# A change to a kernel

A Trainium2 kernel in Tile. Each change is traced through the code before it is run; then its result is given, and at the end why.

## The inputs

From the reference program:

~~~python
D_MODEL = 1024
BATCH = 1
SEQ = 256
DEPTH = 2
N_MIXERS = 2
N_A_LAYERS = (DEPTH + 1) // 2
N_B_LAYERS = DEPTH // 2
EPS = 1e-6
D_FF = ((8 * D_MODEL // 3 + 127) // 128) * 128
A_DK = 128
A_DV = 128
A_HEADS = D_MODEL // A_DK
A_CONV = 4
A_CHUNK = 64
B_HD = 64
B_HEADS = D_MODEL // B_HD
B_KV_HEADS = 4
B_WINDOW = 128
B_BLOCK = 128
DEPTH_2 = 1
HEAD_DIM = 64
ATTN_Q_HEADS = D_MODEL // (2 * HEAD_DIM)
ATTN_KV_HEADS = ATTN_Q_HEADS // 4
ATTN_GROUP = ATTN_Q_HEADS // ATTN_KV_HEADS
ATTN_WIDTH = ATTN_Q_HEADS * HEAD_DIM
KV_WIDTH = ATTN_KV_HEADS * HEAD_DIM
WINDOW = 128
BLOCK = 128
ROPE_THETA = 500000.0
ROT_DIM = HEAD_DIM // 4
RWKV_HEADS = D_MODEL // (2 * HEAD_DIM)
RWKV_WIDTH = RWKV_HEADS * HEAD_DIM
DECAY_RANK = 64
ICLR_RANK = 64
GATE_RANK = 128
N_BRANCH = 2
D_FF_2 = 4 * D_MODEL
PLE_DIM = 256
NORM_EPS = 1e-6
GN_EPS = 64e-5
O_Q = 0
O_K = O_Q + ATTN_WIDTH
O_V = O_K + KV_WIDTH
O_RWKV = O_V + KV_WIDTH
O_GATE = O_RWKV + RWKV_COLS
_drawn_inputs = setup_inputs
def setup_inputs(seed=0):
    out = dict(first_inputs(seed))
    for name, value in second_inputs(seed + 1).items():
        if name != "x":
            out[name + "_2"] = value
    return out
def setup_inputs(seed=0):
    import zlib
    import numpy as np
    out = dict(_drawn_inputs(seed))
    spreads = {}
    factors = {'ffn1_norm': 3.741,
     'ffn2_norm': 4.946,
     'a_out_norm': 4.998,
     'b_sinks': 8.577,
     'q_norm_2': 8.0,
     'k_norm_2': 8.0,
     'sink_2': 8.0,
     'w2_2': 4.435,
     'k_k_2': 4.038,
     'k_a_2': 3.266,
     'lnx_w_2': 3.857,
     'lnx_b_2': 8.0,
     'norm_ple_2': 26.328,
     'b_b_in': 6.519,
     'b_b_out': 6.877}
    for name, (base, spread) in spreads.items():
        noise = np.random.default_rng([zlib.crc32(name.encode()), seed]).standard_normal(out[name].shape)
        drawn = base * np.exp(spread * noise) if base else spread * noise
        out[name] = __import__('jax').numpy.asarray(drawn.astype(out[name].dtype))
    for name, factor in factors.items():
        out[name] = (out[name] * factor).astype(out[name].dtype)
    return out
~~~

## The kernel

This version passes the check below. Parts that the changes do not touch are left out, as marked.

~~~python
from contextlib import ExitStack
import numpy as np
import concourse.bass as bass
import concourse.tile as tile
from concourse import mybir
F32 = mybir.dt.float32
F32R = mybir.dt.float32r
AF = mybir.ActivationFunctionType
ALU = mybir.AluOpType
PSUM = bass.MemoryType.PSUM
P = 128
D = 1024
KT = D // P
NFF = 22
EPS = 1e-6
NEG = -1e30
VEC_COLS = {}
def _vec_layout():
    at = 0
    for name, n in (
        ("ffn1_0", 8), ("ffn1_1", 8), ("mix_0", 8), ("mix_1", 8), ("ffn2_0", 8), ("ffn2_1", 8),
        ("norm_mix", 8), ("norm_ffn", 8), ("norm_ple", 8), ("conv", 96), ("b_qk", 10),
        ("mu", 14), ("a0", 8), ("k_k", 4), ("k_a", 4), ("r_k", 8), ("final", 8),
    ):
        VEC_COLS[name] = (at, n)
        at += n
    return at
VEC_N = _vec_layout()
ROW_COLS = {}
def _row_layout():
    at = 0
    for name, n in (
        ("final", 1024), ("b_out", 1024), ("b_v", 256), ("out_norm", 128), ("dt", 8), ("A_log", 8),
        ("sinks_b", 16), ("sink_2", 8), ("w0", 1024),
        ("lnx_w", 512), ("lnx_b", 512), ("qk_norm", 640),
    ):
        ROW_COLS[name] = (at, n)
        at += n
    return at
ROW_N = _row_layout()
# ... lines 41 to 78 left out
        at = 0
# ... lines 80 to 84 left out
CONSTS, CONST_COLS = _consts()
def program(tc, a, out, stages=None):
    with ExitStack() as ctx:
        _program(ctx, tc, a, out, stages)
def _program(ctx, tc, a, out, stages):
    nc = tc.nc
    def on(name):
        return stages is None or name in stages
    cpool = ctx.enter_context(tc.tile_pool(name="const", bufs=1))
    wpool = ctx.enter_context(tc.tile_pool(name="weights", bufs=1))
    hpool = ctx.enter_context(tc.tile_pool(name="acts", bufs=1))
    psA = ctx.enter_context(tc.tile_pool(name="psA", bufs=4, space=PSUM))
    psB = ctx.enter_context(tc.tile_pool(name="psB", bufs=4, space=PSUM))
    def bank(pool=None):
        pool = pool or psB
        return pool.tile([P, 512], F32, tag="A" if pool is psA else "B", name="bank")
    x = [[cpool.tile([P, 512], F32, tag=f"x{h}{n}", name=f"x{h}{n}") for n in range(2)] for h in range(2)]
# ... lines 102 to 105 left out
    def consts(pool, group):
        v = a["c_" + group]
        cst[group] = pool.tile(list(v.shape), F32, tag="c_" + group, name="c_" + group)
        nc.sync.dma_start(cst[group], v)
    consts(cpool, "base")
    vec = cpool.tile([P, VEC_N], F32, tag="vec", name="vec")
    nc.sync.dma_start(vec, a["vec"])
    def C(name):
        g, o, n = CONST_COLS[name]
        return cst[g][:, o:o + n]
    def V(name):
        o, n = VEC_COLS[name]
        return vec[:, o:o + n]
    def load_row(pool, name, tag=None):
        o, n = ROW_COLS[name]
        t = pool.tile([P, n], F32, tag=tag or "row_" + name, name="row_" + name)
        nc.sync.dma_start(t, a["rows"][0, o:o + n].partition_broadcast(P))
        return t
    ident, ones = C("ident"), C("ones")
    mhalf = cpool.tile([P, 16], F32, tag="mhalf", name="mhalf")
    nc.vector.memset(mhalf, -0.5)
    def weights(ap):
        n = ap.shape[-1]
        raw = wpool.tile([P, n], F32, tag="raw", bufs=4, name="raw")
        nc.sync.dma_start(raw, ap)
        hi = wpool.tile([P, n], F32R, tag="wh", bufs=5, name="wh")
        lo = wpool.tile([P, n], F32R, tag="wl", bufs=5, name="wl")
        nc.scalar.copy(hi, raw)
        nc.vector.tensor_tensor(lo, raw, hi.bitcast(F32), ALU.subtract)
        return hi, lo
    def mm3(o, l, r, start, stop, **kw):
        nc.tensor.matmul(o, l[0], r[0], start=start, stop=False, **kw)
        nc.tensor.matmul(o, l[0], r[1], start=False, stop=False, **kw)
        nc.tensor.matmul(o, l[1], r[0], start=False, stop=stop, **kw)
    def mm(o, lhsT, rhs, start=True, stop=True, **kw):
        nc.tensor.matmul(o, lhsT, rhs, start=start, stop=stop, **kw)
    def rsqrt(o, in_, n):
        nc.gpsimd.tensor_tensor(o, in_, mhalf[:, :n], ALU.pow)
    def split_act(src, n, tag="aT", bufs=3):
        hi = hpool.tile([P, n], F32R, tag=tag + "h", bufs=bufs, name="ah")
        lo = hpool.tile([P, n], F32R, tag=tag + "l", bufs=bufs, name="al")
        nc.scalar.copy(hi, src)
        nc.vector.tensor_tensor(lo, src, hi.bitcast(F32), ALU.subtract)
        return hi, lo
    def norm_T(wn):
        hT = []
        for kp in range(KT // 2):
            ps = bank()
            for q in range(2):
                k = 2 * kp + q
                for h in range(2):
                    c = k % 4
                    nc.tensor.transpose(ps[:, q * 256 + h * P:q * 256 + (h + 1) * P],
                                        x[h][k // 4][:, c * P:(c + 1) * P], ident)
            for q in range(2):
                k = 2 * kp + q
                hi = hpool.tile([P, 256], F32R, tag="hTh", bufs=8, name="hTh")
                lo = hpool.tile([P, 256], F32R, tag="hTl", bufs=8, name="hTl")
                src = ps[:, q * 256:(q + 1) * 256]
                nc.scalar.activation(hi, src, AF.Copy, scale=wn[:, k:k + 1])
                nc.vector.scalar_tensor_tensor(lo, src, wn[:, k:k + 1], hi.bitcast(F32), ALU.mult, ALU.subtract)
                hT.append((hi, lo))
        return hT
    def norm_stats():
        st = hpool.tile([P, 8], F32, tag="nstat", bufs=2, name="nstat")
        for n in range(2):
            for h in range(2):
                junk = hpool.tile([P, 512], F32, tag="junk", bufs=1, name="junk")
                nc.scalar.activation(junk, x[h][n], AF.Square, accum_out=st[:, n * 2 + h:n * 2 + h + 1])
        nc.vector.tensor_tensor(st[:, 4:6], st[:, 0:2], st[:, 2:4], ALU.add)
        nc.vector.tensor_scalar(st[:, 4:6], st[:, 4:6], 1.0 / D, EPS, ALU.mult, ALU.add)
        rstd = hpool.tile([P, 2], F32, tag="rstd", bufs=2, name="rstd")
        rsqrt(rstd, st[:, 4:6], 2)
        return rstd
    def across(rstd):
        ps = bank()
        for h in range(2):
            dg = hpool.tile([P, P], F32, tag="dg", bufs=2, name="dg")
            nc.vector.tensor_scalar(dg, ident, rstd[:, h:h + 1], None, ALU.mult)
            mm(ps[:, h * P:(h + 1) * P], ones, dg)
        rb = hpool.tile([P, 256], F32, tag="rb", bufs=2, name="rb")
        nc.scalar.copy(rb, ps[:, :256])
        return rb
    def norm(wn):
        hT = norm_T(wn)
        rstd = norm_stats()
        return hT, rstd, across(rstd)
    def token_major(hT, blocks, n, pool=None):
        accs = [bank(pool) for _ in range(2)]
        per = 1024 // n
        for i, ap in enumerate(blocks):
            w = weights(ap)
            for q in range(per):
                k = per * i + q
                for h in range(2):
                    mm3(accs[h][:, :n], [t[:, h * P:(h + 1) * P] for t in hT[k]],
                        [t[:, q * n:(q + 1) * n] for t in w], k == 0, k == len(hT) - 1)
        return accs
    def channel_major(hT, ap, pool=None):
        w = weights(ap)
        ps = bank(pool)[:, :256]
        for k in range(KT):
            mm3(ps, [t[:, k * P:(k + 1) * P] for t in w], hT[k], k == 0, k == KT - 1)
        return ps
    class Residual:
        def __init__(self, total, scale=None, hold=3):
            self.acc = [[bank(psA) for _ in range(2)] for _ in range(2)]
            self.total, self.scale, self.hold = total, scale, hold
            self.i, self.held = 0, []
        def _mms(self, i, aT, w, n):
            for h in range(2):
                mm3(self.acc[h][n], [t[:, h * P:(h + 1) * P] for t in aT],
                    [t[:, n * 512:(n + 1) * 512] for t in w], i == 0, i == self.total - 1)
        def add(self, aT, w):
            i = self.i
            self.i += 1
            if i < self.total - self.hold:
                for n in range(2):
                    self._mms(i, aT, w, n)
                return
            self.held.append((i, aT, w))
            if self.i == self.total:
                for n in range(2):
                    for e in self.held:
                        self._mms(*e, n)
                    for h in range(2):
                        if self.scale is None:
                            nc.vector.tensor_tensor(x[h][n], self.acc[h][n], x[h][n], ALU.add)
                        else:
                            sc = self.scale if isinstance(self.scale, float) else self.scale[:, h:h + 1]
                            nc.vector.scalar_tensor_tensor(x[h][n], self.acc[h][n], sc, x[h][n], ALU.mult, ALU.add)
    def ffn(w, wn):
        hT, rstd, rb = norm(wn)
        half = hpool.tile([P, 2], F32, tag="half", bufs=2, name="half")
        nc.vector.tensor_scalar(half, rstd, 0.5, None, ALU.mult)
        res = Residual(NFF, half)
        pend = None
        for j in range(NFF):
            g, u, d = (weights(w[j, :, i * 1024:(i + 1) * 1024]) for i in range(3))
            ps = bank()
            for k in range(KT):
                for i, t in enumerate((g, u)):
                    mm3(ps[:, i * 256:(i + 1) * 256], [z[:, k * P:(k + 1) * P] for z in t], hT[k],
                        k == 0 and i == 0, k == KT - 1, skip_group_check=True)
            gs = hpool.tile([P, 256], F32, tag="gs", bufs=2, name="gs")
            nc.vector.tensor_tensor(gs, ps[:, 0:256], rb, ALU.mult)
            nc.scalar.activation(gs, gs, AF.Silu)
            av = hpool.tile([P, 256], F32, tag="av", bufs=2, name="av")
            nc.vector.tensor_tensor(av, ps[:, 256:512], gs, ALU.mult)
            if pend:
                res.add(*pend)
            pend = (split_act(av, 256), d)
        res.add(*pend)
    def tri_inverse(pool, L, nu, masks, sign, transposed):
        def bc(m):
            return m.unsqueeze(1).to_broadcast([P, nu, P])
        def t4(tag, bufs=2):
            return pool.tile([P, nu, P], F32, tag=tag, bufs=bufs, name=tag)
        def flat(ps):
            return ps[:, :nu * P].rearrange("p (u s) -> p u s", u=nu)
        op = ALU.subtract if sign > 0 else ALU.add
        X, Y = t4("X", 2 if transposed else 4), t4("Y", 3 if transposed else 2)
        Lm = t4("Lm")
        nc.vector.tensor_tensor(Lm, L, bc(masks[0]), ALU.mult)
        nc.vector.tensor_tensor(X, bc(ident), Lm, op)
        ps = bank()
        for u in range(nu):
            nc.tensor.transpose(ps[:, u * P:(u + 1) * P], Lm[:, u], ident)
        nc.vector.tensor_tensor(Y, bc(ident), flat(ps), op)
        for l in range(1, len(masks)):
            last = l == len(masks) - 1
            Lm = t4("Lm")
            nc.vector.tensor_tensor(Lm, L, bc(masks[l]), ALU.mult)
# ... lines 279 to 281 left out
            T = t4("T")
            nc.scalar.copy(T, flat(ps))
            psx = psy = None
            if transposed or not last:
                psy = bank()
                for u in range(nu):
                    mm(psy[:, u * P:(u + 1) * P], X[:, u], T[:, u])
            if not transposed or not last:
                psx = bank()
                for u in range(nu):
                    mm(psx[:, u * P:(u + 1) * P], T[:, u], X[:, u])
            for M, ps in ((X, psx), (Y, psy)):
                if ps is not None:
                    nc.vector.tensor_tensor(M, M, flat(ps), op)
        return Y if transposed else X
    def deltanet():
        H = 8
        SC = P ** -0.5
        hT, rstd, rb = norm(V("mix_0"))
        with tc.tile_pool(name="delta", bufs=1) as dp:
            def tl(shape, tag, bufs=1, dt=F32):
                return dp.tile([P] + list(shape), dt, tag=tag, bufs=bufs, name=tag)
            def col(tag):
                return tl([2, H], "c_" + tag)
            def flat(t):
                return t.rearrange("p c h -> p (c h)")
            consts(dp, "delta")
            onw, dt, alog = (load_row(dp, n) for n in ("out_norm", "dt", "A_log"))
            wba = tl([KT * 16], "wba")
            nc.sync.dma_start(wba, a["a_w_ba"])
            wbah, wbal = tl([KT * 16], "wbah", dt=F32R), tl([KT * 16], "wbal", dt=F32R)
            nc.scalar.copy(wbah, wba)
            nc.vector.tensor_tensor(wbal, wba, wbah.bitcast(F32), ALU.subtract)
            hrstd = tl([2], "hrstd")
            nc.vector.tensor_scalar(hrstd, rstd, 0.5, None, ALU.mult)
            ps = bank()
            for k in range(KT):
                mm3(ps[:16, :256], [t[:, k * 16:(k + 1) * 16] for t in (wbah, wbal)], hT[k], k == 0, k == KT - 1)
            baT = dp.tile([16, 256], F32, tag="baT", name="baT")
            nc.scalar.copy(baT, ps[:16, :256])
            ps = bank()
            for c in range(2):
                nc.tensor.transpose(ps[:, c * 16:(c + 1) * 16], baT[:, c * P:(c + 1) * P], ident[:16, :16])
            ba = tl([2, 16], "ba")
            for c in range(2):
                nc.vector.tensor_scalar(ba[:, c], ps[:, c * 16:(c + 1) * 16], rstd[:, c:c + 1], None, ALU.mult)
            beta, e, g, z = (col(n) for n in ("beta", "e", "g", "z"))
            nc.scalar.activation(beta, ba[:, :, 0:8], AF.Tanh, scale=0.5)
            nc.vector.tensor_scalar(beta, beta, 0.5, 0.5, ALU.mult, ALU.add)
            nc.vector.tensor_tensor(z, ba[:, :, 8:16], dt.unsqueeze(1).to_broadcast([P, 2, H]), ALU.add)
            nc.vector.scalar_tensor_tensor(e, z, -1.0, z, ALU.mult, ALU.min)
            nc.scalar.activation(e, e, AF.Exp)
            nc.scalar.activation(alog, alog, AF.Exp)
            nc.scalar.activation(e, e, AF.Ln, bias=ones[:, 0:1])
            nc.vector.scalar_tensor_tensor(z, z, 0.0, e, ALU.max, ALU.add)
            nc.vector.scalar_tensor_tensor(g, z, -1.0, alog.unsqueeze(1).to_broadcast([P, 2, H]), ALU.mult, ALU.mult)
            ps = bank()
            mm(ps[:, 0:16], C("tri"), flat(g))
# ... lines 340 to 343 left out
            nc.vector.tensor_tensor(flat(kd), ps[:, 16:32], flat(G), ALU.subtract)
            nc.scalar.activation(kd, kd, AF.Exp)
            nc.scalar.activation(eG, G, AF.Exp)
            conv = V("conv").rearrange("p (t j) -> p t j", j=4)
            v3 = lambda y: y.rearrange("p (c t) -> p c t", c=2)
            vu = lambda y: y.rearrange("p (u t) -> p u t", t=P)
            pairs = []
            def decays(pr):
                gt = tl([2, 2, P], "gt")
                nc.vector.tensor_tensor(gt, C("tri").unsqueeze(1).unsqueeze(1).to_broadcast([P, 2, 2, P]),
                                        g[:, :, 2 * pr:2 * pr + 2].unsqueeze(3).to_broadcast([P, 2, 2, P]), ALU.mult)
                ps = bank()
                mm(ps, ones, gt.rearrange("p c h t -> p (c h t)"))
                GA, GL = tl([4, P], "GA", 2), tl([4, P], "GL", 2)
                for dst, m, bias, scale in ((GA, "maskA", nG, 1.0), (GL, "maskL", G, -1.0)):
                    gm = tl([4, P], "gm", 2)
                    nc.vector.tensor_tensor(gm, vu(ps), C(m).unsqueeze(1).to_broadcast([P, 4, P]), ALU.add)
                    for u in range(4):
                        h = 2 * pr + u % 2
                        nc.scalar.activation(dst[:, u], gm[:, u], AF.Exp, bias=bias[:, u // 2, h:h + 1], scale=scale)
                return GA, GL
            def project(h, i, dst):
                ps = channel_major(hT, a["a_w_qkv"][h, i], psA)
                xp = tl([260], "xp", 2)
                nc.vector.memset(xp[:, 0:3], 0.0)
                nc.vector.tensor_tensor(xp[:, 3:259], ps, rb, ALU.mult)
                acc = tl([256], "cacc", 2)
                cw = conv[:, i * 8 + h]
                nc.scalar.activation(acc, xp[:, 0:256], AF.Copy, scale=cw[:, 0:1])
                for j in range(1, 4):
                    nc.vector.scalar_tensor_tensor(acc, xp[:, j:j + 256], cw[:, j:j + 1], acc, ALU.mult, ALU.add)
                th = tl([256], "th", 2)
                nc.scalar.activation(th, acc, AF.Tanh, scale=0.5)
                nc.vector.scalar_tensor_tensor(dst, v3(th), 1.0, v3(acc), ALU.add, ALU.mult)
            for pr in range(4):
                GA, GL = decays(pr)
                KQ = tl([2, 2, 2, P], "KQ", 2)
# ... lines 381 to 383 left out
                for hh in range(2):
# ... lines 385 to 414 left out
                    for c in range(2):
                        nc.vector.scalar_tensor_tensor(L4[:, 2 * c + hh], pk4[:, c, 0], b2[:, c, hh:hh + 1],
                                                       GL[:, 2 * c + hh], ALU.mult, ALU.mult)
                    hv = lambda t: t.rearrange("p (c e) s -> p c e s", c=2)[:, :, hh]
                    nc.vector.tensor_tensor(hv(AT), pk4[:, :, 1], hv(GA), ALU.mult)
                Y = tri_inverse(dp, L4, 4, [C(f"lev{l}") for l in range(7)], 1, True)
                U = tl([4, P], "U", 2)
                O = tl([4, P], "O", 4)
                cs4 = tl([2, 2], "cs4", 4)
                pairs.append((O, cs4))
                ps = bank()
                for hh in range(2):
# ... lines 427 to 440 left out
                for hh in range(2):
                    nc.scalar.activation(qs[:, hh], ps1[:, 256 + hh * P:256 + (hh + 1) * P], AF.Copy,
                                         scale=eG[:, 1, 2 * pr + hh:2 * pr + hh + 1])
                ps2 = bank()
                for hh in range(2):
                    mm(ps2[:, hh * P:(hh + 1) * P], Y[:, 2 + hh], R[:, 2 + hh])
                nc.scalar.copy(U[:, 2:4], vu(ps2[:, 0:256]))
                po = bank()
                for u in range(4):
                    mm(po[:, u * P:(u + 1) * P], AT[:, u], U[:, u])
                nc.scalar.copy(O[:, 0:2], vu(po[:, 0:256]))
                nc.vector.tensor_tensor(O[:, 2:4], vu(po[:, 256:512]), qs, ALU.add)
                ssq, m4 = tl([2, 2], "ssq", 2), tl([2, 2], "m4", 2)
                for u in range(4):
                    junk = tl([P], "junk2")
                    nc.scalar.activation(junk, O[:, u], AF.Square, accum_out=ssq[:, u // 2, u % 2:u % 2 + 1])
                rqp = rq[:, :, 2 * pr:2 * pr + 2]
                nc.vector.tensor_tensor(m4, rqp, rqp, ALU.mult)
                nc.vector.tensor_tensor(m4, m4, ssq, ALU.mult)
                nc.vector.tensor_scalar(m4, m4, 1.0 / P, EPS, ALU.mult, ALU.add)
                rsqrt(flat(m4), flat(m4), 4)
                nc.vector.scalar_tensor_tensor(cs4, m4, 0.5, rqp, ALU.mult, ALU.mult)
            res = Residual(KT)
            for n in range(2):
                accs = token_major(hT, [a["a_w_z"][n, i] for i in range(4)], 512)
                zs = [tl([4, P], t, 2) for t in ("GA", "GL")]
                for h in range(2):
                    tz, zr = tl([4, P], "gm", 2), tl([4, P], "gm", 2)
                    nc.scalar.activation(tz, vu(accs[h]), AF.Tanh, scale=hrstd[:, h:h + 1])
                    nc.vector.scalar_tensor_tensor(zr, vu(accs[h]), rstd[:, h:h + 1],
                                                   onw.unsqueeze(1).to_broadcast([P, 4, P]), ALU.mult, ALU.mult)
                    nc.vector.scalar_tensor_tensor(zs[h], tz, 1.0, zr, ALU.add, ALU.mult)
                for i in range(4):
                    h = 4 * n + i
                    O, cs4 = pairs[h // 2]
                    ps = bank()
                    for c in range(2):
                        ont = tl([P], "ont", 2)
                        nc.vector.scalar_tensor_tensor(ont, O[:, 2 * c + h % 2], cs4[:, c, h % 2:h % 2 + 1],
                                                       zs[c][:, i], ALU.mult, ALU.mult)
                        nc.tensor.transpose(ps[:, c * P:(c + 1) * P], ont, ident)
                    res.add(split_act(ps[:, :256], 256), weights(a["a_w_out"][h]))
    def sliding_window():
        hT, rstd, rb = norm(V("mix_1"))
        with tc.tile_pool(name="swa", bufs=1) as sp:
            def tl(shape, tag, bufs=1, dt=F32):
                return sp.tile([P] + list(shape), dt, tag=tag, bufs=bufs, name=tag)
            consts(sp, "swa")
            bv, bo, sk = (load_row(sp, n) for n in ("b_v", "b_out", "sinks_b"))
            for n in range(2):
                for h in range(2):
                    nc.gpsimd.tensor_tensor(x[h][n], x[h][n], bo[:, n * 512:(n + 1) * 512], ALU.add)
            nsk = tl([16], "nsk")
            nc.vector.tensor_scalar(nsk, sk, -1.0, None, ALU.mult)
            bqk = V("b_qk")
            def project(t, dst):
                ps = channel_major(hT, a["b_w_qk"][t], psA)
                tmp = tl([256], "ptmp", 2)
                nc.vector.tensor_tensor(tmp, ps, rb, ALU.mult)
                nc.scalar.activation(dst, tmp, AF.Identity, bias=bqk[:, t:t + 1])
            kT = [tl([256], f"kT{i}") for i in range(2)]
            for i in range(2):
                project(8 + i, kT[i])
            acc = token_major(hT, [a["b_w_v"][i] for i in range(2)], 256, psA)
            v = tl([2, 256], "v")
            for c in range(2):
                nc.vector.scalar_tensor_tensor(v[:, c], acc[c][:, :256], rstd[:, c:c + 1], bv, ALU.mult, ALU.add)
            res = None
            outs = []
            for i in range(2):
                po = [None, None]
                den = tl([2, 8], "den", 2)
                nm = tl([8, 2], "nm", 2)
                pend = []
                for g in range(4):
                    qT = tl([256], "qT", 2)
                    project(i * 4 + g, qT)
                    for e in range(2):
                        kv, j = 2 * i + e, e * 4 + g
                        hd = kv * 4 + g
                        r = slice(e * 64, e * 64 + 64)
                        ps = bank()
                        mm(ps[:, 0:128], qT[r, 0:P], kT[i][r, 0:P])
                        mm(ps[:, 128:384], qT[r, P:256], kT[i][r, :])
                        sm = tl([384], "sm", 2)
                        mx = tl([2], "mx", 2)
                        band = C("band")
                        nc.vector.tensor_tensor_reduce(out=sm[:, 0:128], in0=ps[:, 0:128], in1=band[:, 128:256], scale=1.0,
                                                       scalar=-3e38, op0=ALU.add, op1=ALU.max, accum_out=mx[:, 0:1])
                        nc.vector.tensor_tensor_reduce(out=sm[:, 128:384], in0=ps[:, 128:384], in1=band, scale=1.0,
                                                       scalar=-3e38, op0=ALU.add, op1=ALU.max, accum_out=mx[:, 1:2])
                        nc.vector.tensor_scalar(nm[:, j], mx, -0.125, nsk[:, hd:hd + 1], ALU.mult, ALU.min)
                        pr = tl([384], "pr", 3)
                        for b, (lo, hi) in enumerate(((0, 128), (128, 384))):
                            nc.scalar.activation(pr[:, lo:hi], sm[:, lo:hi], AF.Exp, scale=0.125, bias=nm[:, j, b:b + 1],
                                                 accum_out=den[:, b, j:j + 1])
                        pt = bank()
                        for w in range(3):
                            nc.tensor.transpose(pt[:, w * P:(w + 1) * P], pr[:, w * P:(w + 1) * P], ident)
                        prT = tl([384], "prT", 3)
                        nc.vector.tensor_copy(prT, pt[:, :384])
                        if po[0] is None:
                            po = [bank(psA) for _ in range(2)]
                        vs = slice(kv * 64, kv * 64 + 64)
                        os_ = slice(j * 64, j * 64 + 64)
                        mm(po[0][:, os_], prT[:, 0:P], v[:, 0, vs])
                        mm(po[1][:, os_], prT[:, P:256], v[:, 0, vs], True, False)
                        mm(po[1][:, os_], prT[:, 256:384], v[:, 1, vs], False, True)
                es = tl([2, 8], "es", 2)
                for b in range(2):
                    nc.vector.tensor_tensor(es[:, b], sk[:, i * 8:i * 8 + 8], nm[:, :, b], ALU.add)
                nc.scalar.activation(es, es, AF.Exp)
                nc.vector.tensor_tensor(den, den, es, ALU.add)
                nc.vector.reciprocal(den, den)
                for b in range(2):
                    o = tl([8, 64], "o", 4)
                    nc.vector.tensor_tensor(o, po[b].rearrange("p (j d) -> p j d", j=8),
                                            den[:, b].unsqueeze(2).to_broadcast([P, 8, 64]), ALU.mult)
                    outs.append(o.rearrange("p j d -> p (j d)"))
            res = Residual(KT)
            for k in range(KT):
                i, c = k // 4, k % 4
                ps = bank()
                for b in range(2):
                    nc.tensor.transpose(ps[:, b * P:(b + 1) * P], outs[2 * i + b][:, c * P:(c + 1) * P], ident)
                res.add(split_act(ps[:, :256], 256), weights(a["b_w_out"][k]))
    def sub_pool(name):
        pool = tc.tile_pool(name=name, bufs=1)
        class Sub:
            def __enter__(self):
                self.pool = pool.__enter__()
                return self
            def __exit__(self, *e):
                return pool.__exit__(*e)
            def __call__(self, shape, tag, bufs=1, dt=F32):
                return self.pool.tile([P] + list(shape), dt, tag=tag, bufs=bufs, name=tag)
        return Sub()
    c4 = lambda y: y.rearrange("p (c t) -> p c t", c=4)
    h8 = lambda y: y.rearrange("p (h s) -> p h s", h=8)
    b8 = lambda y: y.unsqueeze(2).to_broadcast([P, 8, 64])
    outer, inner = slice(0, 4, 3), slice(1, 3)
    CHUNK_COL = {("o", 0): 0, ("i", 0): 1, ("i", 1): 2, ("o", 1): 3}
    def second_mixer():
        wc = hpool.tile([P, 8], F32, tag="wc", bufs=1, name="wc")
        nc.vector.tensor_tensor(wc, V("final"), V("norm_mix"), ALU.mult)
        hT = norm_T(wc)
        r1 = norm_stats()
        with sub_pool("fin") as fp:
            fin = load_row(fp.pool, "final")
            for n in range(2):
                for h in range(2):
                    nc.vector.scalar_tensor_tensor(x[h][n], x[h][n], r1[:, h:h + 1], fin[:, n * 512:(n + 1) * 512],
                                                   ALU.mult, ALU.mult)
        if stages is not None and stages[-1] == "fn":
            return
        r2 = norm_stats()
        rstd = hpool.tile([P, 2], F32, tag="rstd2", bufs=1, name="rstd2")
        nc.vector.tensor_tensor(rstd, r1, r2, ALU.mult)
        rb = across(rstd)
        with sub_pool("attn_out") as keep:
            attn = gqa(keep, hT, rstd)
            with sub_pool("rwkv") as keep2:
                rw = rwkv(keep2, hT, rb)
                merge(hT, rstd, attn, rw)
    def shifted(pt, hT, rb, t, dst):
        ps = channel_major(hT, a["w_rwkv"][t], psA)
        zp = pt([258], "zp", 2)
        nc.vector.memset(zp[:, 0:258:257], 0.0)
        nc.vector.tensor_tensor(zp[:, 1:257], ps, rb, ALU.mult)
        zm = pt([256], "zm")
        nc.scalar.activation(zm, zp[:, 1:257], AF.Copy, scale=omm[:, t:t + 1])
        zn = pt([256], "zn", 2)
        nc.vector.tensor_tensor(zn, zp[:, 0:256], zp[:, 2:258], ALU.add)
        nc.vector.scalar_tensor_tensor(dst, zn, hmu[:, t:t + 1], zm, ALU.mult, ALU.add)
    def rwkv(keep, hT, rb):
        BK = [[keep([2, 4, 64], f"BK{t}{d}") for d in range(2)] for t in range(4)]
        AR = [[keep([2, 4, 64], f"AR{t}{d}") for d in range(2)] for t in range(4)]
# ... lines 618 to 624 left out
        py = [bank(psA) for _ in range(2)]
# ... lines 626 to 632 left out
    omm = cpool.tile([P, 14], F32, tag="omm", name="omm")
    hmu = cpool.tile([P, 14], F32, tag="hmu", name="hmu")
    nc.vector.tensor_scalar(omm, V("mu"), -1.0, 1.0, ALU.mult, ALU.add)
    nc.vector.tensor_scalar(hmu, V("mu"), 0.5, None, ALU.mult)
    def rwkv_prep(pt, hT, rb, BK, AR, sf, vtok, bon, gl):
# ... lines 638 to 644 left out
        EH = float(np.exp(-0.5) / 2)
# ... lines 646 to 728 left out
        nc.scalar.activation(gl, gl, AF.Tanh, scale=0.5)
        nc.vector.tensor_scalar(gl, gl, 0.5, 0.5, ALU.mult, ALU.add)
    def rwkv_scan(st, BK, AR, sf, vtok, py):
# ... lines 732 to 738 left out
        S = st([4, 2, P], "S")
        nc.gpsimd.memset(S, 0.0)
        for i in range(4):
# ... lines 742 to 745 left out
            def both(M, t, d):
                c = cs[d]
                return M[t][d][:, c // 2, 2 * (c % 2):2 * (c % 2) + 2].rearrange("p w s -> p (w s)")
            def part(M, t, d, which):
                c = cs[d]
                return M[t][d][:, c // 2, CHUNK_COL[(which, c % 2)]]
            M = [st([8, P], "M", 3) for _ in range(2)]
            Z = Zs[par]
# ... lines 754 to 763 left out
            UV = [st([512], "UV", 3) for _ in range(2)]
# ... lines 765 to 773 left out
            X = [tri_inverse(st.pool, Z[g], 4, [C(f"lev{par}{l}") for l in range(6)], -1, False) for g in range(2)]
# ... lines 775 to 787 left out
            R = st([512], "R")
# ... lines 789 to 813 left out
    def rwkv_post(pt, py, vtok, bon, gl, rw):
# ... lines 815 to 817 left out
        for m in range(2):
# ... lines 819 to 835 left out
            nc.vector.tensor_tensor(yc, yc, pg, ALU.mult)
    def merge(hT, rstd, attn, rw):
        with sub_pool("merge") as pt:
            hrstd = pt([2], "hrstd")
# ... lines 840 to 866 left out
            for k in range(KT):
# ... lines 868 to 870 left out
                res.add(split_act(ps[:, :256], 256), weights(a["w_out"][k]))
    def gqa(keep, hT, rstd):
        outs = [keep([512], f"ao{m}") for m in range(2)]
        with sub_pool("gqa") as tl:
            gqa_body(tl, hT, rstd, outs)
        return outs
    def gqa_body(tl, hT, rstd, outs):
        consts(tl.pool, "gqa")
        qkn, sk = load_row(tl.pool, "qk_norm"), load_row(tl.pool, "sink_2")
        nsk = tl([8], "nsk")
# ... lines 881 to 884 left out
        vs = []
# ... lines 886 to 947 left out
    def ffn_relu2():
        hT = norm_T(V("norm_ffn"))
        rstd = norm_stats()
        sq = hpool.tile([P, 2], F32, tag="half", bufs=2, name="half")
        nc.vector.tensor_tensor(sq, rstd, rstd, ALU.mult)
        res = Residual(32, sq)
        pend = None
        for j in range(32):
            ps = channel_major(hT, a["w_ff1"][j])
            d = weights(a["w_ff2"][j])
            r = hpool.tile([P, 256], F32, tag="gs", bufs=2, name="gs")
            nc.scalar.activation(r, ps, AF.Relu)
            av = hpool.tile([P, 256], F32, tag="av", bufs=2, name="av")
# ... lines 961 to 965 left out
    def ple():
        with tc.tile_pool(name="ple", bufs=1) as sp:
            pT = sp.tile([P, 512], F32, tag="pT", name="pT")
# ... lines 969 to 972 left out
            for n in range(2):
                pw = []
                acc = token_major(ps_, [a["w_ple"][n]], 512, psA)
                for h in range(2):
                    t = sp.tile([P, 512], F32, tag="pw", bufs=4, name="pw")
# ... lines 978 to 980 left out
                for h in range(2):
                    g = sp.tile([P, 512], F32, tag="pg", bufs=2, name="pg")
# ... lines 983 to 1008 left out
def pack(inputs):
    A = {k: np.asarray(v) for k, v in inputs.items()}
    o = {"x": A["x"][0], **CONSTS}
    def tiles(w, n):
        K, N = w.shape
        return w.reshape(K // P, P, N // n, n).transpose(2, 0, 1, 3)
    def pieces(w, n, per):
        t = tiles(w, n)
        B, KK = t.shape[:2]
        return t.reshape(B, KK // per, per, P, n).transpose(0, 1, 3, 2, 4).reshape(B, KK // per, P, per * n)
    def glu(gu, down):
        g = np.stack([pieces(w, P, KT)[:, 0] for w in (gu[:, :NFF * P], gu[:, NFF * P:])], axis=2)
        return np.concatenate([g.reshape(NFF, P, 2 * D), down.reshape(NFF, P, D)], axis=2)
# ... lines 1022 to 1034 left out
    B = {k[:-2]: v for k, v in A.items() if k.endswith("_2")}
    w = B["w_in"][0]
    q2 = np.concatenate([np.arange(64) + 64 * hd for t in range(4) for hd in (t, 4 + t)])
# ... lines 1038 to 1053 left out
    def put(name, v):
        at, n = VEC_COLS[name]
        vec[:, at:at + n] = v
    def cols(v):
        return v.reshape(-1, P).T
# ... lines 1059 to 1069 left out
    def putr(name, v):
        at, n = ROW_COLS[name]
        row[0, at:at + n] = v.reshape(-1)
# ... lines 1073 to 1083 left out
    putr("qk_norm", np.concatenate([np.tile(B["q_norm"][0], 8), np.tile(B["k_norm"][0], 2)]))
    o["vec"], o["rows"] = vec, row
    return {k: np.ascontiguousarray(v) for k, v in o.items()}
def kernel(**inputs):
# ... lines 1088 to 1091 left out
    for name, v in pack(inputs).items():
        arrays[f"in_{name}_dram"] = v
        aps[name] = nc.dram_tensor(f"in_{name}_dram", v.shape, mybir.dt.from_np(v.dtype), kind="ExternalInput").ap()
    out = nc.dram_tensor("out_0_dram", (256, D), F32, kind="ExternalOutput").ap()
# ... lines 1096 to 1100 left out
~~~

## The check

Each version is built for the chip and then run in the instruction-level simulator with its race detector on. The run must end, and the outputs must be finite and agree with the reference within bounds. A version can fail by a data race, a semaphore race, a deadlock, NaN or inf, wrong values, a read of memory that it has not written, or a refusal by the build. The simulator fills memory that was never written with NaN and refuses most reads of bytes that still belong to an earlier tile. Tile gives a tile its slot at its first write; tiles of one tag take their slots in the order in which the code first writes them, while other ready work may be reordered; a deadlock over slots is found when the kernel is built.

## Change 1, to the kernel above

~~~diff
--- before.py
+++ after.py
@@ -188,10 +188,9 @@
         return rb
     def norm(wn):
         hT = norm_T(wn)
-        rstd = norm_stats()
-        return hT, rstd, across(rstd)
+        return hT, norm_stats()
     def token_major(hT, blocks, n, pool=None):
-        accs = [bank(pool) for _ in range(2)]
+        accs = [bank(pool or psA) for _ in range(2)]
         per = 1024 // n
         for i, ap in enumerate(blocks):
             w = weights(ap)
@@ -209,7 +208,7 @@
         return ps
     class Residual:
         def __init__(self, total, scale=None, hold=3):
-            self.acc = [[bank(psA) for _ in range(2)] for _ in range(2)]
+            self.acc = None
             self.total, self.scale, self.hold = total, scale, hold
             self.i, self.held = 0, []
         def _mms(self, i, aT, w, n):
@@ -219,6 +218,8 @@
         def add(self, aT, w):
             i = self.i
             self.i += 1
+            if self.acc is None:
+                self.acc = [[bank(psA) for _ in range(2)] for _ in range(2)]
             if i < self.total - self.hold:
                 for n in range(2):
                     self._mms(i, aT, w, n)
@@ -235,7 +236,8 @@
                             sc = self.scale if isinstance(self.scale, float) else self.scale[:, h:h + 1]
                             nc.vector.scalar_tensor_tensor(x[h][n], self.acc[h][n], sc, x[h][n], ALU.mult, ALU.add)
     def ffn(w, wn):
-        hT, rstd, rb = norm(wn)
+        hT, rstd = norm(wn)
+        rb = None
         half = hpool.tile([P, 2], F32, tag="half", bufs=2, name="half")
         nc.vector.tensor_scalar(half, rstd, 0.5, None, ALU.mult)
         res = Residual(NFF, half)
@@ -247,6 +249,8 @@
                 for i, t in enumerate((g, u)):
                     mm3(ps[:, i * 256:(i + 1) * 256], [z[:, k * P:(k + 1) * P] for z in t], hT[k],
                         k == 0 and i == 0, k == KT - 1, skip_group_check=True)
+            if rb is None:
+                rb = across(rstd)
             gs = hpool.tile([P, 256], F32, tag="gs", bufs=2, name="gs")
             nc.vector.tensor_tensor(gs, ps[:, 0:256], rb, ALU.mult)
             nc.scalar.activation(gs, gs, AF.Silu)
@@ -297,7 +301,7 @@
     def deltanet():
         H = 8
         SC = P ** -0.5
-        hT, rstd, rb = norm(V("mix_0"))
+        hT, rstd = norm(V("mix_0"))
         with tc.tile_pool(name="delta", bufs=1) as dp:
             def tl(shape, tag, bufs=1, dt=F32):
                 return dp.tile([P] + list(shape), dt, tag=tag, bufs=bufs, name=tag)
@@ -317,6 +321,7 @@
             ps = bank()
             for k in range(KT):
                 mm3(ps[:16, :256], [t[:, k * 16:(k + 1) * 16] for t in (wbah, wbal)], hT[k], k == 0, k == KT - 1)
+            rb = across(rstd)
             baT = dp.tile([16, 256], F32, tag="baT", name="baT")
             nc.scalar.copy(baT, ps[:16, :256])
             ps = bank()
@@ -481,7 +486,7 @@
                         nc.tensor.transpose(ps[:, c * P:(c + 1) * P], ont, ident)
                     res.add(split_act(ps[:, :256], 256), weights(a["a_w_out"][h]))
     def sliding_window():
-        hT, rstd, rb = norm(V("mix_1"))
+        hT, rstd = norm(V("mix_1"))
         with tc.tile_pool(name="swa", bufs=1) as sp:
             def tl(shape, tag, bufs=1, dt=F32):
                 return sp.tile([P] + list(shape), dt, tag=tag, bufs=bufs, name=tag)
@@ -493,70 +498,87 @@
             nsk = tl([16], "nsk")
             nc.vector.tensor_scalar(nsk, sk, -1.0, None, ALU.mult)
             bqk = V("b_qk")
+            rb = None
             def project(t, dst):
+                nonlocal rb
                 ps = channel_major(hT, a["b_w_qk"][t], psA)
+                if rb is None:
+                    rb = across(rstd)
                 tmp = tl([256], "ptmp", 2)
                 nc.vector.tensor_tensor(tmp, ps, rb, ALU.mult)
                 nc.scalar.activation(dst, tmp, AF.Identity, bias=bqk[:, t:t + 1])
             kT = [tl([256], f"kT{i}") for i in range(2)]
-            for i in range(2):
-                project(8 + i, kT[i])
-            acc = token_major(hT, [a["b_w_v"][i] for i in range(2)], 256, psA)
             v = tl([2, 256], "v")
+            band = C("band")
+            den, nm = tl([2, 16], "den"), tl([16, 2], "nm")
+            po = {}
+            outs = []
+            def scores(i, g, e, qT):
+                j = i * 8 + e * 4 + g
+                r = slice(e * 64, e * 64 + 64)
+                ps = bank()
+                mm(ps[:, 0:128], qT[r, 0:P], kT[i][r, 0:P])
+                mm(ps[:, 128:384], qT[r, P:256], kT[i][r, :])
+                sm, mx = tl([384], "sm", 2), tl([2], "mx", 2)
+                nc.vector.tensor_tensor_reduce(out=sm[:, 0:128], in0=ps[:, 0:128], in1=band[:, 128:256], scale=1.0,
+                                               scalar=-3e38, op0=ALU.add, op1=ALU.max, accum_out=mx[:, 0:1])
+                nc.vector.tensor_tensor_reduce(out=sm[:, 128:384], in0=ps[:, 128:384], in1=band, scale=1.0,
+                                               scalar=-3e38, op0=ALU.add, op1=ALU.max, accum_out=mx[:, 1:2])
+                nc.vector.tensor_scalar(nm[:, j], mx, -0.125, nsk[:, j:j + 1], ALU.mult, ALU.min)
+                pr = tl([384], "pr", 3)
+                for b, (lo, hi) in enumerate(((0, 128), (128, 384))):
+                    nc.scalar.activation(pr[:, lo:hi], sm[:, lo:hi], AF.Exp, scale=0.125, bias=nm[:, j, b:b + 1],
+                                         accum_out=den[:, b, j:j + 1])
+                return i, g, e, pr
+            def turn(i, g, e, pr):
+                pt = bank()
+                for w in range(3):
+                    nc.tensor.transpose(pt[:, w * P:(w + 1) * P], pr[:, w * P:(w + 1) * P], ident)
+                prT = tl([384], "prT", 3)
+                nc.vector.tensor_copy(prT, pt[:, :384])
+                return i, g, e, prT
+            def values(i, g, e, prT):
+                kv, j = 2 * i + e, e * 4 + g
+                if i not in po:
+                    po[i] = [bank(psA) for _ in range(2)]
+                vs, os_ = slice(kv * 64, kv * 64 + 64), slice(j * 64, j * 64 + 64)
+                mm(po[i][0][:, os_], prT[:, 0:P], v[:, 0, vs])
+                mm(po[i][1][:, os_], prT[:, P:256], v[:, 0, vs], True, False)
+                mm(po[i][1][:, os_], prT[:, 256:384], v[:, 1, vs], False, True)
+                if (e, g) == (1, 3):
+                    c8 = slice(i * 8, i * 8 + 8)
+                    es = tl([2, 8], "es", 2)
+                    for b in range(2):
+                        nc.vector.tensor_tensor(es[:, b], sk[:, c8], nm[:, c8, b], ALU.add)
+                    nc.scalar.activation(es, es, AF.Exp)
+                    nc.vector.tensor_tensor(es, den[:, :, c8], es, ALU.add)
+                    nc.vector.reciprocal(es, es)
+                    for b in range(2):
+                        o = tl([8, 64], "o", 4)
+                        nc.vector.tensor_tensor(o, po[i][b].rearrange("p (j d) -> p j d", j=8),
+                                                es[:, b].unsqueeze(2).to_broadcast([P, 8, 64]), ALU.mult)
+                        outs.append(o.rearrange("p j d -> p (j d)"))
+            project(8, kT[0])
+            acc = token_major(hT, [a["b_w_v"][i] for i in range(2)], 256)
             for c in range(2):
                 nc.vector.scalar_tensor_tensor(v[:, c], acc[c][:, :256], rstd[:, c:c + 1], bv, ALU.mult, ALU.add)
-            res = None
-            outs = []
+            q1, q2 = [], []
+            def advance(n1, n2):
+                while len(q2) > n2:
+                    values(*q2.pop(0))
+                while len(q1) > n1:
+                    q2.append(turn(*q1.pop(0)))
             for i in range(2):
-                po = [None, None]
-                den = tl([2, 8], "den", 2)
-                nm = tl([8, 2], "nm", 2)
-                pend = []
                 for g in range(4):
                     qT = tl([256], "qT", 2)
                     project(i * 4 + g, qT)
+                    if (i, g) == (0, 2):
+                        project(9, kT[1])
                     for e in range(2):
-                        kv, j = 2 * i + e, e * 4 + g
-                        hd = kv * 4 + g
-                        r = slice(e * 64, e * 64 + 64)
-                        ps = bank()
-                        mm(ps[:, 0:128], qT[r, 0:P], kT[i][r, 0:P])
-                        mm(ps[:, 128:384], qT[r, P:256], kT[i][r, :])
-                        sm = tl([384], "sm", 2)
-                        mx = tl([2], "mx", 2)
-                        band = C("band")
-                        nc.vector.tensor_tensor_reduce(out=sm[:, 0:128], in0=ps[:, 0:128], in1=band[:, 128:256], scale=1.0,
-                                                       scalar=-3e38, op0=ALU.add, op1=ALU.max, accum_out=mx[:, 0:1])
-                        nc.vector.tensor_tensor_reduce(out=sm[:, 128:384], in0=ps[:, 128:384], in1=band, scale=1.0,
-                                                       scalar=-3e38, op0=ALU.add, op1=ALU.max, accum_out=mx[:, 1:2])
-                        nc.vector.tensor_scalar(nm[:, j], mx, -0.125, nsk[:, hd:hd + 1], ALU.mult, ALU.min)
-                        pr = tl([384], "pr", 3)
-                        for b, (lo, hi) in enumerate(((0, 128), (128, 384))):
-                            nc.scalar.activation(pr[:, lo:hi], sm[:, lo:hi], AF.Exp, scale=0.125, bias=nm[:, j, b:b + 1],
-                                                 accum_out=den[:, b, j:j + 1])
-                        pt = bank()
-                        for w in range(3):
-                            nc.tensor.transpose(pt[:, w * P:(w + 1) * P], pr[:, w * P:(w + 1) * P], ident)
-                        prT = tl([384], "prT", 3)
-                        nc.vector.tensor_copy(prT, pt[:, :384])
-                        if po[0] is None:
-                            po = [bank(psA) for _ in range(2)]
-                        vs = slice(kv * 64, kv * 64 + 64)
-                        os_ = slice(j * 64, j * 64 + 64)
-                        mm(po[0][:, os_], prT[:, 0:P], v[:, 0, vs])
-                        mm(po[1][:, os_], prT[:, P:256], v[:, 0, vs], True, False)
-                        mm(po[1][:, os_], prT[:, 256:384], v[:, 1, vs], False, True)
-                es = tl([2, 8], "es", 2)
-                for b in range(2):
-                    nc.vector.tensor_tensor(es[:, b], sk[:, i * 8:i * 8 + 8], nm[:, :, b], ALU.add)
-                nc.scalar.activation(es, es, AF.Exp)
-                nc.vector.tensor_tensor(den, den, es, ALU.add)
-                nc.vector.reciprocal(den, den)
-                for b in range(2):
-                    o = tl([8, 64], "o", 4)
-                    nc.vector.tensor_tensor(o, po[b].rearrange("p (j d) -> p j d", j=8),
-                                            den[:, b].unsqueeze(2).to_broadcast([P, 8, 64]), ALU.mult)
-                    outs.append(o.rearrange("p j d -> p (j d)"))
+                        advance(1, 1)
+                        q1.append(scores(i, g, e, qT))
+            advance(0, 0)
+            advance(0, 0)
             res = Residual(KT)
             for k in range(KT):
                 i, c = k // 4, k % 4
~~~

### Trace

1. Hunks in the diff's order.
 - `norm` returns `hT, norm_stats()`; `across` moves to the callers (one psB bank, tags "dg", "rb").
 - `token_major`: default pool moves from psB to psA (tag "A").
 - `Residual`: the four `bank(psA)` calls move from `__init__` to the first `add`.
 - `ffn`: `rb = across(rstd)` after the first gate/up group.
 - `deltanet`: two-value unpack; `rb` after the beta/alpha matmuls.
 - `sliding_window`: `rb` made in the first `project`; `den` and `nm` hold 16 heads; attention split into `scores`, `turn`, `values` behind queues `q1`, `q2`; `kT[1]` projected at (i, g) = (0, 2); `token_major` called without psA, so psA by the new default.

2. `norm` callers. The printed ones are `ffn`, `deltanet` and `sliding_window`, and all three now unpack two values. `second_mixer` and `ffn_relu2` call `norm_T` and `norm_stats` directly. Parts of `merge`, `gqa_body` and `ple` are left out, so a caller there cannot be seen. Nothing printed is left with a three-value unpack.

3. `ffn`. Is `rb` written before its first read? At j = 0, `ps` is written by 48 matmuls, then `rb = across(rstd)` runs, then `nc.vector.tensor_tensor(gs, ps[:, 0:256], rb, ALU.mult)` reads it. At j = 1 to 21 `rb` is not None and is reused. psB has four banks: at j = 0 one holds `ps` and one holds the bank of `across`, which `nc.scalar.copy(rb, ps[:, :256])` frees. `rb` has bufs=2 and one tile per call. The order is sound.

4. `Residual` in `ffn`. Slots are taken at first write, so moving the `bank(psA)` calls from construction to the first `add` leaves the first write where it was, in the first `_mms`. For NFF = 22, add 0 writes `acc[0..1][0..1]`, four banks, which is all of psA. Add 21 flushes adds 19, 20 and 21 and the vector adds into `x` read the banks, which then free. No other psA tile is first written inside that window in `ffn`: its `ps` is `bank()`, psB. That use is consistent.

5. `deltanet`, beginning. `ps = bank()` collects 24 matmuls, then `rb = across(rstd)` takes a second psB bank, then `baT` copies `ps`. Two psB banks live of four. `rb` is next read in `project`, after it. `project` uses `channel_major(hT, ..., psA)`, one psA bank at a time, released by the multiply with `rb`. Parts of the pair loop are left out; nothing in them is changed by the diff.

6. `deltanet`, the closing loop. The unchanged lines are `res = Residual(KT)`, then for n in 0, 1: `accs = token_major(hT, [a["a_w_z"][n, i] for i in range(4)], 512)` with no pool argument. Before, `bank(None)` meant psB. Now `bank(pool or psA)` means psA. Question: can both `accs` and `res.acc` have slots when they need them? psA is `bufs=4` and every psA tile carries tag "A", so there are four slots.
 - n = 0: `accs` takes A slots 1 and 2. Its readers are the Tanh and the `zr` multiply for h = 0, 1. They need only `hrstd`, `rstd` and `onw`, so both slots are released before or around add 0.
 - add 0 (n = 0, i = 0): `self.acc` is made and, since 0 < 8 - 3 = 5, `_mms(0, ...)` writes for n = 0 and n = 1, h = 0 and h = 1. Four tiles, four slots. psA is full. The two `accs` slots are recycled for this, which is possible.
 - adds 1, 2, 3 accumulate into the same four banks, since i < 5.
 - n = 1: `token_major` first writes two new "A" tiles. All four slots belong to `res.acc`, whose last readers are the vector adds into `x[h][n]`, issued only when `self.i == self.total`, at add 7.

7. Can add 7 come without those two slots? Adds 4 to 7 belong to n = 1. Each takes `split_act(ps[:, :256], 256)`, where `ps` is the transpose of `ont`, and `ont` is formed from `zs[c][:, i]`. The `zs` of n = 1 come from `tz` and `zr`, both reading `vu(accs[h])` of n = 1. So the chain is: `accs` of n = 1 needs a slot of tag "A"; the slot needs the final reads of `res.acc`; those need add 7; add 7 needs `zs` of n = 1; `zs` needs `accs` of n = 1. It is a cycle.

8. Could reordering of ready work break the cycle? Tiles of one tag are first written in the code's order, so the n = 1 `accs` come after the four `res.acc` tiles of add 0 and cannot be placed ahead. The hold of 3 does not help: only adds 5, 6 and 7 are held, while adds 0 to 4 write at once. The lazy creation in `add` postpones the four banks past the n = 0 `accs` alone. The cycle holds on every schedule. With `token_major` on psB, the two n = 1 banks had their own pool beside the four residual banks, which is why that line passed earlier.

9. `sliding_window`, remaining places. psA: `project` holds one bank at a time, `acc` two, released into `v`; `po[0]` two, plus one for a `project`. `po[1]` is first written after the finishing step of i = 0, at (e, g) = (1, 3), has read `po[0]`. The `Residual` there comes after both. No cycle appears.

10. Its indices. `j = i * 8 + e * 4 + g` equals the former `hd = kv * 4 + g` with kv = 2i + e, so `nsk`, `nm` and `den` columns match, and `sk[:, c8]` matches the former slice. `kT[1]` is projected at (0, 2), before the i = 1 scores read it. `v` is written before any `values`. The queue depth is one in `q1` and about one in `q2`, inside `pr` bufs=3 and `prT` bufs=3. The two `advance(0, 0)` calls drain `q2`, turn the last `q1` entry, then run its `values`, so i = 1 also finishes. `es` ends as the reciprocal of the full denominator.

11. Weighing. Only one fault appears, steps 6 to 8: after add 0, psA is fully held by the residual while n = 1's z projection asks for two more of its slots. It is certain and is met while slots are being allotted, before any value is computed. The forecast is that the build will find a slot deadlock in `deltanet`.

Verdict before the run: it deadlocks (chance of passing: 3 in 100).

### Result

The version deadlocked.

~~~text
DeadlockException: Deadlock detected!
Tile bank_4510 (needed by I-4518, InstMatmult from kernel.py::137) is waiting for a slot of tag 'A' of pool 'psA' (bufs=4); all of that tag's slots are held by bank_4407, bank_4408, bank_4409, bank_4410.
Tile wh_4638 (needed by I-4640, InstTensorCopy from kernel.py::133) is waiting for a slot of tag 'wh' (without tag= or offset=, a tile's tag is its name) of pool 'weights' (bufs=5); all of that tag's slots are held by wh_4514, wh_4532, wh_4550, wh_4568, wh_4609.
Tile raw_4790 (needed by I-4791, InstDMACopy from kernel.py::130) is waiting for a slot of tag 'raw' (without tag= or offset=, a tile's tag is its name) of pool 'weights' (bufs=4); all of that tag's slots are held by raw_4636, raw_4653, raw_4670, raw_4784.
If the tiles on a line above must be live at the same time, raise bufs= for their tag or give some of them another tag.
  line 1118, in kernel: with tile.TileContext(nc) as tc:
~~~

## Trying a fix

Steps 6 to 8 found this fault. The message's bank_4407 to bank_4410 match the four residual banks of add 0, and bank_4510 the first z bank of n = 1, refused by psA's bufs=4. The waits of wh_4638 and raw_4790 are likely weight prefetch backed up behind it. The new default in `token_major` set it off.

~~~diff
--- before.py
+++ after.py
@@ -191,5 +191,5 @@
         return hT, norm_stats()
     def token_major(hT, blocks, n, pool=None):
-        accs = [bank(pool or psA) for _ in range(2)]
+        accs = [bank(pool) for _ in range(2)]
         per = 1024 // n
         for i, ap in enumerate(blocks):
@@ -560,5 +560,5 @@
                         outs.append(o.rearrange("p j d -> p (j d)"))
             project(8, kT[0])
-            acc = token_major(hT, [a["b_w_v"][i] for i in range(2)], 256)
+            acc = token_major(hT, [a["b_w_v"][i] for i in range(2)], 256, psA)
             for c in range(2):
                 nc.vector.scalar_tensor_tensor(v[:, c], acc[c][:, :256], rstd[:, c:c + 1], bv, ALU.mult, ALU.add)
~~~

The z banks return to psB, where two of them and the transpose bank fit in four slots while the residual keeps psA. Any left-out caller without a pool gets psB again too, and `b_w_v` keeps psA by name. The remaining risk is a second fault behind the deadlock, in the queued attention or the moved `across`. Its psA peak is two `po` banks plus one for `project`, and its indices matched, so a pass is likely. Chance of passing: 90 in 100.

The patched version passed the check.

The run confirms that the cycle is gone and that no fault showed behind it; the patched version was not run on a chip. The patch cures the fault and adds no ordering. It gives up one part of the change, the psA default in `token_major`, while the queued attention, the late `across` calls and the lazy `self.acc` stay. Those hunks passed together, and no run tested one alone. No other printed call needs mending.

## Why change 1 failed

A slot is reused only after its tile's last reader, and tiles of one tag are first written in code order; the second follows from the check's text. An accumulator must therefore not share a full tag with inputs of its own later terms that are first written after it. Before the change, `bank(None)` meant psB, and that kept the deltanet z accumulators out of the residual's pool.

On a chip. The build stops while the instructions are being ordered, so no program exists and nothing reaches a chip.

The trace in hindsight. The forecast was right, and steps 6 and 7 decided it. Step 8's reason that reordering cannot help also stands, since the four residual tiles are first written earlier in the code.

Two statements are false, though neither touches the forecast. Step 10 miscounts the queues: `advance(1, 1)` runs before each append, so in the steady state `q1` and `q2` each reach two entries. The first `advance(0, 0)` runs two `values` and turns the last two `q1` entries, whose `values` the second call runs; this still fits `pr` and `prT` with bufs=3. Step 8 says that the lazy creation in `add` postpones the four banks. It postpones only the `bank(psA)` calls and no slot, because slots are taken at the first write, which step 4 rightly says did not move.

Step 5 rested partly on left-out lines of the pair loop, and step 2 on left-out callers of `norm`; the patched version, which keeps both, shows that neither broke anything. Its pass also bears out, in the simulator, the conclusions of steps 3, 9 and 10: `rb` made late in `ffn`, the use of psA in `sliding_window`, and the queue indices.

To carry over. When a helper's default pool changes, visit each call that omits the argument and count that tag's slots against accumulators which stay open across the call. Here four residual banks filled a four-slot tag while their own later inputs needed two more.
